# A change to a kernel

A Trainium2 kernel in raw Bass for eight cores. Each change is traced through the code before it is run; then its result is given, and at the end why.

## The inputs

From the reference program:

~~~python
D_MODEL = 1024
BATCH = 16
SEQ = 2048
DEPTH = 2
HEAD_DIM_A = 64
N_HEADS_A = 6
D_A = N_HEADS_A * HEAD_DIM_A
HEAD_DIM_B = 96
N_HEADS_B = 4
D_B = N_HEADS_B * HEAD_DIM_B
POOL_WINDOWS = (2, 4, 8, 16)
N_GROUPS_C = len(POOL_WINDOWS)
GROUP_DIM_C = 64
D_C = N_GROUPS_C * GROUP_DIM_C
D_MIX = D_A + D_B + D_C
D_IN = 2 * D_A + 2 * D_B + D_C
CONV_WIDTH = 31
CHUNK = 128
D_FF = ((8 * D_MODEL // 3 + 255) // 256) * 256
RMS_EPS = 1e-6
LN_EPS = 1e-5
kernel_name = "hybrid_conv_gmlp_pool_block"
def setup_inputs(seed: int = 0) -> dict:
    key = jax.random.key(seed)
    ks = jax.random.split(key, 20)
    n = lambda k, shape, s: jax.random.normal(k, shape, jnp.float32) * s
    L = DEPTH
    return {
        "x": n(ks[0], (BATCH, SEQ, D_MODEL), 1.0),
        "norm1_g": 1.0 + n(ks[1], (L, D_MODEL), 0.02),
        "w_in": n(ks[2], (L, D_MODEL, D_IN), D_MODEL ** -0.5),
        "conv_w": n(ks[3], (L, CONV_WIDTH, D_A), CONV_WIDTH ** -0.5),
        "conv_b": n(ks[4], (L, D_A), 0.01),
        "conv_ln_g": 1.0 + n(ks[5], (L, D_A), 0.02),
        "conv_ln_b": n(ks[6], (L, D_A), 0.01),
        "w_pw": n(ks[7], (L, D_A, D_A), D_A ** -0.5),
        "sg_ln_g": 1.0 + n(ks[8], (L, D_B), 0.02),
        "sg_ln_b": n(ks[9], (L, D_B), 0.01),
        "w_s": n(ks[10], (L, N_HEADS_B, CHUNK, CHUNK), CHUNK ** -0.5),
        "b_s": 1.0 + n(ks[11], (L, N_HEADS_B, CHUNK), 0.02),
        "w_pool": n(ks[12], (L, N_GROUPS_C, GROUP_DIM_C, GROUP_DIM_C), GROUP_DIM_C ** -0.5),
        "pool_scale": 1.0 + n(ks[13], (L, D_C), 0.02),
        "w_out": n(ks[14], (L, D_MIX, D_MODEL), D_MIX ** -0.5),
        "norm2_g": 1.0 + n(ks[15], (L, D_MODEL), 0.02),
        "w_gate_up": n(ks[16], (L, D_MODEL, 2 * D_FF), D_MODEL ** -0.5),
        "w_down": n(ks[17], (L, D_FF, D_MODEL), D_FF ** -0.5),
        "final_g": 1.0 + n(ks[18], (D_MODEL,), 0.02),
    }
~~~

## The kernel

This version passes the check below. Parts that the changes do not touch are left out, as marked.

~~~python
import numpy as np
import concourse.bass as bass
import concourse.mybir as mybir
from concourse.bass_utils import run_bass_kernel_spmd
F32 = mybir.dt.float32
BF16 = mybir.dt.bfloat16
AF = mybir.ActivationFunctionType
ALU = mybir.AluOpType
D = 1024
S = 2048
NT = 512
NJ = S // NT
NTC = S // 128
DA = 384
# ... lines 15 to 20 left out
CW = 31
ZH = 16
W = ZH + NT
NB = S // 32
NG = DA // 4
# ... lines 26 to 28 left out
CHUNKS = [(0, 6), (6, 6), (12, 6), (18, 4)]
LASTC = len(CHUNKS) - 1
# ... lines 31 to 40 left out
class Count:
    def __init__(self, nc, name, values, step=1):
        self.sem = nc.alloc_semaphore(name)
        self.step = step
        self.n = 0
        self.known = bool(values.get("complete"))
        self.values = values.setdefault(name, {})
    def up(self, *event):
        self.n += self.step
        self.values[event] = self.n
        return self.sem
    def at(self, *event):
        return self.values[event] if self.known else self.values.get(event, self.step)
# ... lines 54 to 70 left out
        return i, self.counts[name].sem, self.counts[name].at("bank", *prev)
# ... lines 72 to 76 left out
def build_pass(nseq, L, values):
    nc = bass.Bass("TRN2", target_bir_lowering=False)
    def din(name, shape):
        return nc.dram_tensor(name, list(shape), F32, kind="ExternalInput").ap()
    x_d = din("x", [nseq, S, D])
    norm1_g_d = din("norm1_g", [L, D])
    w_in_d = din("w_in", [L, D, DIN])
    conv_w_d = din("conv_w", [L, CW, DA])
# ... lines 85 to 91 left out
    b_s_d = din("b_s", [L, 4, 128])
    w_pool_d = din("w_pool", [L, 4, 64, 64])
    pool_scale_d = din("pool_scale", [L, DC])
    w_out_d = din("w_out", [L, D, D])
    norm2_g_d = din("norm2_g", [L, D])
    w_gu_d = din("w_gate_up", [L, D, 2 * DFF])
    w_down_d = din("w_down", [L, DFF, D])
    final_g_d = din("final_g", [D])
# ... lines 100 to 105 stand in the diff
        nbytes = int(np.prod(shape[1:])) * (4 if dt == F32 else 2)
        nbytes = (nbytes + 31) // 32 * 32
        c = cur if at is None else at
        off = c[0]
        c[0] += nbytes
        assert c[0] <= (top if at is None else at[1]), (name, c, top)
        return nc.alloc_sbuf_tensor_at(name, list(shape), dt, offset=off)
# ... lines 113 to 125 left out
    rsd = alloc("rsd", [128, 3, 16], F32)
# ... lines 127 to 134 left out
    rD = region(12288)
# ... lines 136 to 139 left out
    hT = alloc("hT", [128, NJ, 8, NT], BF16, rH())
# ... lines 141 to 145 left out
    cst[0] = alloc("c_lo", [128, 32, NG], F32, c)
# ... lines 147 to 149 left out
    w_out = alloc("w_out_sb", [128, 8, D], BF16, c)
    cA = [c[0], c[1]]
    yst = [alloc("yst%d" % i, [128, 4, DA], BF16, cA) for i in range(2)]
    ctk = [alloc("ct0", [128, 4, DA], F32, c), alloc("ct1", [128, 4, DA], F32, rC())]
# ... lines 154 to 159 stand in the diff
    ug = alloc("ug", [128, 3, NT], BF16, c)
    sg = [alloc("sg%d" % i, [128, DA], F32, rT(1536 * i)) for i in range(2)]
    junk = alloc("junk", [128, D], BF16, rD(1024))
# ... lines 163 to 174 left out
    hb_main = [alloc("hb%d" % i, [128, D], BF16, c) for i in range(4)]
# ... lines 176 to 183 left out
    hbB = alloc("hbB", [128, D], BF16, c)
# ... lines 185 to 198 left out
    pvst = [alloc("pvst%d" % i, [32, 128], F32, c) for i in range(L)]
    wlF = alloc("wlF", [128, L, NG], F32, c)
    bank = [nc.alloc_psum_tensor("bank%d" % i, [128, 512], F32) for i in range(8)]
    bankb = [b[:].bitcast(BF16) for b in bank]
    pe_ = Count(nc, "pe", values)
    dv_ = Count(nc, "dve", values)
    ac_ = Count(nc, "act", values)
    gp_ = Count(nc, "pool", values)
# ... lines 207 to 215 stand in the diff
    d_bs = Count(nc, "dma_bs", values, 16 * 6)
    d_cb = Count(nc, "dma_cb", values, 16 * 4)
    d_ws = Count(nc, "dma_ws", values, 16)
    d_gf = Count(nc, "dma_gf", values, 16)
    d_wag = Count(nc, "dma_wag", values, 16)
    d_wuvz = [Count(nc, "dma_wuvz%d" % i, values, 16) for i in range(3)]
# ... lines 222 to 232 stand in the diff
        if l > 0:
            return (s, l - 1)
        return (s - 1, L - 1) if s > 0 else None
    def next_of(s, l):
        if l + 1 < L:
# ... lines 238 to 251 stand in the diff
    def lead_of(s, l):
        return 4 if s == 0 and l == 0 else 10 if l > 0 else 5
    def late_fold(s, l):
        return s == 0 and l == 0
    def pvc(l, i):
        return pv[:, l, i:i + 1]
    def y_pieces(e, j, parts, sem):
        for b in parts:
            for c4 in range(4):
                i0 = 1 + 16 * j + b
                e.dma_start(out=pbuf[32 * c4:32 * c4 + 32, i0:i0 + 13:4, :],
                            in_=yst[j % 2][32 * b:32 * b + 32, :, c4 * NG:(c4 + 1) * NG]).then_inc(sem, 16)
# ... lines 264 to 271 stand in the diff
                (conv_ln_b_d[l], PV_LNB, 3), (pool_scale_d[l], PV_PS, 2), (sg_ln_g_d[l], PV_SGG, 3),
                (sg_ln_b_d[l], PV_SGB, 3)]
        for src, r0, nr in srcs:
            e.dma_start(out=pvst[l][r0:r0 + nr, :], in_=src.rearrange("(r c) -> r c", c=128)).then_inc(
                d_par[l].sem, 16)
    def tensor_engine(e):
        def group(*name):
            i, sem, v = BK.take(*name)
            if sem is not None:
# ... lines 281 to 287 left out
        def norm_tr(tag, tc):
            i = group("T", tag, tc)
            if hb_on_act(tag, tc):
                e.wait_ge(ac_.sem, ac_.at("hb", tag, tc))
            else:
                e.wait_ge(gp_.sem, gp_.at("hb", tag, tc))
            for k in range(8):
                ins = e.transpose(bankb[i][:, k * 128:(k + 1) * 128], hb_of(tag, tc)[:, k * 128:(k + 1) * 128], identb[:])
# ... lines 296 to 302 stand in the diff
                    e.wait_ge(d_wag.sem, d_wag.at(s, l))
                run(bank[i][:, 0:DA], [(hT[:, j, k, q * 128:(q + 1) * 128], w_ag[:, k, h * DA:(h + 1) * DA])
# ... lines 305 to 331 left out
        def fold_w(s, l):
            e.wait_ge(d_wo.sem, d_wo.at(s, l))
            e.wait_ge(ac_.sem, ac_.at("bank", "plT", s, l))
            for h in range(2):
# ... lines 336 to 340 left out
                for m in range(2):
                    i = group("wc", s, l, h, m)
                    run(bank[i][:], [(wplT[:, m, :], w_out[:, 6 + m, hc])]).then_inc(pe_.up("wc", s, l, h, m), 1)
        def spatial(s, l, j):
            e.wait_ge(ac_.sem, ac_.at("vn", s, l, j, 3))
# ... lines 346 to 352 left out
        def conv(s, l, n):
# ... lines 354 to 356 left out
            if n == 0:
                for j in range(NJ):
                    e.wait_ge(d_p[j].sem, d_p[j].at(s, l))
                e.wait_ge(d_ph.sem, d_ph.at(s, l))
# ... lines 361 to 401 left out
        def ya_tr(s, l, j):
            e.wait_ge(ac_.sem, ac_.at("cn", s, l, j, 3))
# ... lines 404 to 409 left out
        def out_proj(s, l, tc):
            j, q = tc // 4, tc % 4
            if q == 0:
# ... lines 413 to 419 stand in the diff
                    if n == 5 and q == 0 and h == 0:
                        e.wait_ge(ac_.sem, ac_.at("bank", "YA", s, l, j, 2))
                    ins = e.matmul(bank[i][:], hT[:, j, k, q * 128:(q + 1) * 128], w_out[:, k, h * 512:(h + 1) * 512],
                                   start=(n == 0), stop=(n == 7))
                ins.then_inc(pe_.up("wo", s, l, tc, h), 1)
        def gate_up(s, l, f, j):
            fp, half = f // 2, f % 2
            sl = fp % NRING
            fc = slice(half * 128, half * 128 + 128)
# ... lines 429 to 435 stand in the diff
                    pe_.up(nm, s, l, f, j), 1)
        def down(s, l, ci, tc):
            f0, nf = CHUNKS[ci]
            tok = slice(tc * 128, (tc + 1) * 128)
            if tc == 0:
                e.wait_ge(d_wd.sem, d_wd.at(s, l, ci))
            if tc % 4 == 0:
                e.wait_ge(dv_.sem, dv_.at("bank", "up", s, l, f0 + nf - 1, tc // 4))
# ... lines 444 to 465 left out
        for s, l in SL:
            t1 = (1, s, l)
            first = s == 0 and l == 0
            lead = lead_of(s, l)
            if first:
                for tc in range(4):
                    norm_tr(t1, tc)
# ... lines 473 to 475 left out
                for n in range(3, 7):
# ... lines 477 to 483 stand in the diff
                        taps(1, n)
                if first and tc == 6:
# ... lines 486 to 494 stand in the diff
            ya_tr(s, l, 0)
            spatial(s, l, NJ - 1)
            t2 = (2, s, l)
            for tc in range(NTC):
# ... lines 499 to 517 stand in the diff
                    for j in range(NJ):
                        for f in range(f0, f0 + nf):
                            gate_up(s, l, f, j)
# ... lines 521 to 527 stand in the diff
    def vector_engine(e):
        def norm_put(tag, tc):
            j, q = tc // 4, tc % 4
            if tag == (1, 0, 0) and tc == 8:
                e.wait_ge(d_ck.sem, d_ck.at("out"))
            g = pv[:, tag[2], (PV_G1 if tag[0] == 1 else PV_G2):][:, 0:8]
            e.wait_ge(pe_.sem, pe_.at("T", tag, tc))
            e.tensor_tensor(out=hT[:, j, :, q * 128:(q + 1) * 128],
# ... lines 536 to 541 stand in the diff
                if j >= 2:
                    e.wait_ge(d_p[j - 2].sem, d_p[j - 2].at(s, l))
                elif j == 0 and prev_of(s, l) is not None:
                    e.wait_ge(pe_.sem, pe_.at("dn", *prev_of(s, l), LASTC, NTC - 1, 1))
            e.wait_ge(ac_.sem, ac_.at("bank", "g", s, l, tc))
            e.wait_ge(pe_.sem, pe_.at("a", s, l, tc))
            e.tensor_tensor(out=yst[j % 2][:, q, :], in0=sg[tc % 2][:], in1=bank[BK("a", s, l, tc)][:, 0:DA],
                            op=ALU.mult).then_inc(BK.free("dve", "a", s, l, tc), 1)
        def ln_stats(buf, src, ready, done):
            for q in range(4):
                e.wait_ge(*ready(q))
                e.bn_stats(out=buf[:, q, 0:6], in_=src[:, q, :]).then_inc(dv_.up("bn", *done, q), 1)
# ... lines 554 to 559 left out
            e.tensor_scalar(out=buf[:, :, 9:10], in0=buf[:, :, 6:7], scalar1=-1.0, scalar2=None,
                            op0=ALU.mult).then_inc(dv_.up("st", *done), 1)
        def ln_v(s, l, j):
            if j > 0:
                e.wait_ge(ac_.sem, ac_.at("vn", s, l, j - 1, 3))
            elif prev_of(s, l) is not None:
                e.wait_ge(ac_.sem, ac_.at("vn", *prev_of(s, l), NJ - 1, 3))
            ln_stats(lnv, vg, lambda q: (ac_.sem, ac_.at("bank", "v", s, l, j, q)), ("lnv", s, l, j))
        def ln_a(s, l, j):
            e.wait_ge(d_ct[j].sem, d_ct[j].at(s, l))
            if j > 0:
                e.wait_ge(ac_.sem, ac_.at("cn", s, l, j - 1, 3))
            ln_stats(lna, ctk[j % 2], lambda q: (d_ct[j].sem, d_ct[j].at(s, l)), ("lna", s, l, j))
        def gate_b(s, l, j):
            for c in range(3):
                e.wait_ge(pe_.sem, pe_.at("s", s, l, j, c))
                out = hT[:, j, 3 + c, :].rearrange("p (q t) -> p q t", t=128)
                e.scalar_tensor_tensor(out=out, in0=bank[BK("s", s, l, j, c)][:].rearrange("p (q t) -> p q t", t=128),
                                       scalar=pvc(l, PV_SGG + c),
                                       in1=bT[:, c, :].unsqueeze(1).broadcast_to([128, 4, 128]),
                                       op0=ALU.mult, op1=ALU.add).then_inc(BK.free("dve", "s", s, l, j, c), 1)
            e.wait_ge(ac_.sem, ac_.at("bank", "u", s, l, j, 2))
            for c in range(3):
                e.wait_ge(dv_.sem, dv_.at("bank", "s", s, l, j, c))
                e.tensor_tensor(out=hT[:, j, 3 + c, :], in0=hT[:, j, 3 + c, :], in1=ug[:, c, :], op=ALU.mult).then_inc(
                    dv_.up("yb", s, l, j, c), 1)
        def conv_put(s, l, n):
# ... lines 587 to 593 left out
            src = bank[BK("cv", s, l, n)][:].rearrange("p (g b) -> p b g", b=NB)
# ... lines 595 to 603 left out
            e.wait_ge(ac_.sem, ac_.at("bank", "z", s, l, j, 1))
# ... lines 605 to 643 left out
            e.wait_ge(gp_.sem, gp_.at("rstd", tag, tc))
# ... lines 645 to 652 left out
        for i in range(2):
            e.wait_ge(d_wl[i].sem, d_wl[i].at())
        e.tensor_copy(out=wl4[:], in_=wlF[:]).then_inc(dv_.up("wl4"), 1)
        e.wait_ge(gp_.sem, gp_.at("identF"))
        e.wait_ge(gp_.sem, gp_.at("band0"))
        for c4 in range(4):
            ps = slice(32 * c4, 32 * c4 + 32)
            e.tensor_copy(out=band[ps, 33:65], in_=identF[ps, 32 * c4:32 * c4 + 32]).then_inc(dv_.up("band"), 1)
        def taps_put(l, n):
            w = min(5, 64 - 5 * n)
            e.wait_ge(pe_.sem, pe_.at("ck", l, n))
            e.tensor_copy(out=ck[l][:, 5 * n:5 * n + w, :].rearrange("p i g -> p (i g)"),
                          in_=bank[BK("ck", l, n)][:, 0:w * NG]).then_inc(BK.free("dve", "ck", l, n), 1)
# ... lines 666 to 680 left out
        e.wait_ge(dv_.sem, dv_.at("bank", "pv", 0))
# ... lines 682 to 688 left out
        for s, l in SL:
            t1 = (1, s, l)
            first = s == 0 and l == 0
            lead = lead_of(s, l)
            if first:
                for tc in range(4):
                    norm_put(t1, tc)
# ... lines 696 to 698 left out
            for tc in range(NTC):
# ... lines 700 to 706 stand in the diff
                        taps_put(1, n)
# ... lines 708 to 712 left out
            for j in range(NJ):
# ... lines 714 to 733 left out
                if j == NJ - 1:
                    ln_a(s, l, 1)
                pool_finals(s, l, j)
            gate_b(s, l, NJ - 1)
            t2 = (2, s, l)
            for tc in range(NTC):
                for h in range(2):
# ... lines 741 to 748 stand in the diff
                order = [(f, j) for f in range(f0, f0 + nf) for j in range(NJ)]
# ... lines 750 to 766 stand in the diff
                        if slot >= 4:
                            for h in range(2):
# ... lines 769 to 780 stand in the diff
                    for tc in range(NTC):
                        for h in range(2):
                            add_x(tc, h, "dn", s, l, ci, tc, h)
            if nx is None:
                final(s, 15)
    def scalar_engine(e):
        def square(tag, tc):
            kind = tag[0] % 3
            if tag[0] == 3:
                rest = hT[:, tc // 4, 2 * (tc % 4):2 * (tc % 4) + 2, :].rearrange("p k t -> p (k t)")
            elif edge(tag) and tc >= 7:
# ... lines 792 to 797 stand in the diff
                    e.wait_ge(pe_.sem, pe_.at("T", tag, hb_prev(tag, tc)))
# ... lines 799 to 805 stand in the diff
            if edge(tag) and tc >= 7:
                e.wait_ge(pe_.sem, pe_.at("T", tag, tc - 2))
            e.activation(out=hb_of(tag, tc)[:], in_=x[:, tc, :], func=AF.Copy,
                         scale=rsd[:, tag[0], tc:tc + 1]).then_inc(ac_.up("hb", tag, tc), 1)
# ... lines 810 to 815 stand in the diff
                e.wait_ge(dv_.sem, dv_.at("bank", "a", s, l, tc - 2))
            elif tc == 0:
                if prev_of(s, l) is not None:
                    e.wait_ge(pe_.sem, pe_.at("dn", *prev_of(s, l), LASTC, NTC - 1, 1))
# ... lines 820 to 835 left out
        def fold_w(s, l):
            for h in range(2):
                hc = slice(h * 512, (h + 1) * 512)
                e.wait_ge(pe_.sem, pe_.at("wa", s, l, h, 2))
                for ic in range(3):
                    e.activation(out=w_out[:, ic, hc], in_=bank[BK("wa", s, l, h, ic)][:], func=AF.Copy).then_inc(
                        BK.free("act", "wa", s, l, h, ic), 1)
                for m in range(2):
                    e.wait_ge(pe_.sem, pe_.at("wc", s, l, h, m))
                    e.activation(out=w_out[:, 6 + m, hc], in_=bank[BK("wc", s, l, h, m)][:], func=AF.Copy).then_inc(
                        BK.free("act", "wc", s, l, h, m), 1)
        def uvz(s, l, j):
            if j > 0:
                e.wait_ge(ac_.sem, ac_.at("vn", s, l, j - 1, 3))
# ... lines 850 to 857 left out
            if j > 0:
# ... lines 859 to 861 left out
                e.wait_ge(ac_.sem, ac_.at("zhalo", s, l, j))
# ... lines 863 to 877 left out
                e.wait_ge(dv_.sem, dv_.at("yb", s, l, j - 1, 2))
# ... lines 879 to 897 left out
        def expand(r):
            if r == 0:
                e.wait_ge(dv_.sem, dv_.at("stg0"))
                e.wait_ge(dv_.sem, dv_.at("bank", "ck", 0, 12))
# ... lines 902 to 905 left out
            e.activation(out=stg[r % 2][96:128, :, :, 96:128],
                         in_=ck[0][96:128, :, 24 * r:24 * r + 24].rearrange("p (s t) g -> p g s t", t=32),
                         func=AF.Copy).then_inc(ac_.up("xp", r), 1)
        def toe_write(r):
            e.wait_ge(dv_.sem, dv_.at("xp", r, 2))
            e.wait_ge(ac_.sem, ac_.at("xp", r))
# ... lines 912 to 914 left out
        def expand_later(n):
# ... lines 916 to 920 left out
            for c4 in range(4):
                ps = slice(32 * c4, 32 * c4 + 32)
                e.activation(out=stgC[n % 3][ps, :, :, 32 * c4:32 * c4 + 32],
                             in_=ckG[ps, :, 4 * n:4 * n + 4].rearrange("p (s t) g -> p g s t", t=32),
                             func=AF.Copy).then_inc(ac_.up("xp1", n, c4), 1)
        def taps_put(n):
            e.wait_ge(pe_.sem, pe_.at("ck", 1, n))
            e.activation(out=ck[1][:, 5 * n:5 * n + 5, :].rearrange("p i g -> p (i g)"),
                         in_=bank[BK("ck", 1, n)][:, 0:5 * NG], func=AF.Copy).then_inc(BK.free("act", "ck", 1, n), 1)
# ... lines 930 to 932 left out
        for s, l in SL:
            t1 = (1, s, l)
            first = s == 0 and l == 0
            if first:
# ... lines 937 to 941 left out
                hb_act(t1, 3)
# ... lines 943 to 946 left out
                sq_first(s, 5)
# ... lines 948 to 955 stand in the diff
                        sq_first(s, nt)
                        if hb_on_act(t1, nt):
                            hb_act(t1, nt)
# ... lines 959 to 963 left out
                if first and tc in (3, 6, 10, 13):
# ... lines 965 to 973 stand in the diff
            ya_put(s, l, 0)
            cn_apply(s, l, 1)
            t2 = (2, s, l)
            e.wait_ge(dv_.sem, dv_.at("yc", s, l, NJ - 1))
# ... lines 978 to 990 stand in the diff
            for ci, (f0, nf) in enumerate(CHUNKS):
                order = [(f, j) for f in range(f0, f0 + nf) for j in range(NJ)]
                if ci == LASTC:
                    order = [(f, j) for j in range(NJ) for f in range(f0, f0 + nf)]
                for f, j in order:
                    e.wait_ge(pe_.sem, pe_.at("gate", s, l, f, j))
                    if n >= 2:
                        e.wait_ge(dv_.sem, dv_.at("bank", "up", s, l, *hist[n - 2]))
                    hist.append((f, j))
# ... lines 1000 to 1021 stand in the diff
            e.wait_ge(ac_.sem, ac_.at("sq", tag, tc))
            e.tensor_scalar(out=rsd[:, kind, tc:tc + 1], in0=ssq[:, kind, tc:tc + 1], scalar1=RMS_EPS, scalar2=None,
                            op0=ALU.add).then_inc(gp_.up("ms", tag, tc), 1)
            e.wait_ge(gp_.sem, gp_.at("ms", tag, tc))
            e.tensor_tensor(out=rsd[:, kind, tc:tc + 1], in0=rsd[:, kind, tc:tc + 1], in1=mhalf[:, 0:1],
                            op=ALU.pow).then_inc(gp_.up("rstd", tag, tc), 1)
        def ln_scale(name, buf, s, l, j):
# ... lines 1029 to 1032 left out
            e.tensor_tensor(out=buf[:, :, 9:10], in0=buf[:, :, 9:10], in1=buf[:, :, 8:9],
                            op=ALU.mult).then_inc(gp_.up(name, s, l, j), 1)
        def hb_scale(tag, tc):
            rstd(tag, tc)
            if hb_on_act(tag, tc):
                return
            e.wait_ge(gp_.sem, gp_.at("rstd", tag, tc))
            if edge(tag) and tc >= 7:
                e.wait_ge(pe_.sem, pe_.at("T", tag, tc - 2))
            e.tensor_scalar(out=hb_of(tag, tc)[:], in0=x[:, tc, :], scalar1=rsd[:, tag[0], tc:tc + 1], scalar2=None,
                            op0=ALU.mult).then_inc(gp_.up("hb", tag, tc), 1)
# ... lines 1044 to 1052 left out
        def load_pw(s, l):
            e.memset(wpl[:], 0.0).then_inc(gp_.up("wpl0", s, l), 1)
            e.dma_start(out=wpw[:], in_=w_pw_d[l].rearrange("(k p) c -> p k c", p=128)).then_inc(d_wpw.up(s, l), 16)
            e.wait_ge(gp_.sem, gp_.at("wpl0", s, l))
            d_wpl.up(s, l)
            for g in range(4):
                m, h = g // 2, g % 2
                e.dma_start(out=wpl[64 * h:64 * h + 64, m, 64 * h:64 * h + 64], in_=w_pool_d[l, g]).then_inc(
                    d_wpl.sem, 16)
        def y_half(s, l):
            e.wait_ge(dv_.sem, dv_.at("bank", "a", s, l, NTC - 1))
            d_ph.up(s, l)
            y_pieces(e, NJ - 1, (2, 3), d_ph.sem)
        def load_wout(s, l):
            d_wo.up(s, l)
            for k0, k1 in ((0, 3), (6, 8), (3, 6)):
# ... lines 1069 to 1074 stand in the diff
            d_ring[sl].up(s, l, fp)
            for t in range(2):
                e.dma_start(out=ring[sl][:, t], in_=wv[:, :, t * DFF + 256 * fp:t * DFF + 256 * fp + 256]).then_inc(
                    d_ring[sl].sem, 16)
        def load_wd(s, l, ci):
            f0, nf = CHUNKS[ci]
            e.dma_start(out=wd[:, 0:nf, :],
                        in_=w_down_d[l, f0 * 128:(f0 + nf) * 128, :].rearrange("(f p) n -> p f n", p=128)).then_inc(
                d_wd.up(s, l, ci), 16)
# ... lines 1084 to 1086 left out
        e.wait_ge(gp_.sem, gp_.at("band0"))
        e.affine_select(out=identF[:], in_=onesF[:], pattern=[[-1, 128]], compare_op=ALU.is_equal, fill=0.0, base=0,
# ... lines 1089 to 1094 stand in the diff
        for m in range(2):
            e.iota(invc[:, m, :], [[1, ZH]], base=1, channel_multiplier=0,
                   allow_small_or_imprecise_dtypes=True).then_inc(gp_.up("iota"), 1)
        e.wait_ge(gp_.sem, gp_.at("mhalf"))
        for s, l in SL:
            t1 = (1, s, l)
            pr = prev_of(s, l)
            if pr is None:
                for tc in range(0, 4, 2):
                    rstd(t1, tc)
                    rstd(t1, tc + 1)
                    e.wait_ge(gp_.sem, gp_.at("rstd", t1, tc))
                    e.tensor_scalar(out=hb_of(t1, tc)[:], in0=x[:, tc, :], scalar1=rsd[:, 1, tc:tc + 1], scalar2=None,
                                    op0=ALU.mult).then_inc(gp_.up("hb", t1, tc), 1)
                load_ws(s, l)
                e.memset(pbuf[:, 0, :], 0.0).then_inc(gp_.up("pad", s, l), 1)
                for tc in range(4, 9):
                    hb_scale(t1, tc)
                load_win_uvz(s, l)
                for tc in range(9, NTC):
                    hb_scale(t1, tc)
            else:
# ... lines 1117 to 1123 stand in the diff
                    e.wait_ge(pe_.sem, pe_.at("T", t1, NTC - 1))
# ... lines 1125 to 1131 stand in the diff
                    e.wait_ge(d_out[i].sem, d_out[i].at(s - 1, NTC - 2 + i))
            e.memset(zc[:, :, 0:ZH], 0.0).then_inc(gp_.up("zhalo", s, l), 1)
            e.affine_select(out=wsT[:], in_=wsT[:], pattern=[[0, 4], [1, 128]], compare_op=ALU.is_ge, fill=0.0, base=0,
                            channel_multiplier=-1).then_inc(gp_.up("wsT", s, l), 1)
# ... lines 1136 to 1141 stand in the diff
                ln_scale("lnv", lnv, s, l, j)
# ... lines 1143 to 1159 stand in the diff
                e.wait_ge(d_ct[3].sem, d_ct[3].at(s, l))
                load_win_uvz(*nx)
                if l + 1 < L and s == 0:
                    e.wait_ge(ac_.sem, ac_.at("cn", s, l, NJ - 1, 3))
# ... lines 1164 to 1166 left out
                else:
                    load_win_ag(*nx)
            for ci, (f0, nf) in enumerate(CHUNKS):
                if ci < LASTC:
                    for fp in range(f0 // 2, (f0 + nf) // 2):
                        if fp + NRING < NFP:
# ... lines 1173 to 1193 stand in the diff
                e.wait_ge(d_tw[n // 6 % 2].sem, d_tw[n // 6 % 2].at(n // 6))
            if s == 0 and l > 0 and n == 0:
# ... lines 1196 to 1201 left out
        def y_move(s, l, j):
            e.wait_ge(dv_.sem, dv_.at("bank", "a", s, l, 4 * j + 3))
            d_p[j].up(s, l)
            y_pieces(e, j, (0, 1, 2, 3) if j < NJ - 1 else (0, 1), d_p[j].sem)
# ... lines 1206 to 1213 stand in the diff
            for b in range(4):
                for c4 in range(4):
                    i0 = 16 * (j % 2) + b
                    e.dma_start(out=ctk[j % 2][32 * b:32 * b + 32, :, c4 * NG:(c4 + 1) * NG],
                                in_=cst[j // 2][32 * c4:32 * c4 + 32, i0:i0 + 13:4, :]).then_inc(d_ct[j].sem, 16)
        def b_load(s, l):
            d_bs.up(s, l)
            for c, r0, n, h in BSROWS:
                e.dma_start(out=bT[r0:r0 + n, c, :], in_=b_s_d[l, h].partition_broadcast(n)).then_inc(d_bs.sem, 16)
            d_cb.up(s, l)
            for c4 in range(4):
                e.dma_start(out=cbT[32 * c4:32 * c4 + 32, :],
# ... lines 1226 to 1239 stand in the diff
                e.wait_ge(pe_.sem, pe_.at("dn", *pr, LASTC, NTC - 1, 1))
# ... lines 1241 to 1255 stand in the diff
                c_move(s, l, j)
            if l + 1 < L and s == 0:
# ... lines 1258 to 1260 left out
                for n in range(24):
                    e.wait_ge(ac_.sem, ac_.at("xp1", n, 3))
                    e.dma_start(out=toe_d[1, n], in_=stgC[n % 3][:].rearrange("p g s t -> p (g s t)")).then_inc(
                        d_tw1[n % 3].up(n), 16)
            if l + 1 == L:
                e.wait_ge(ac_.sem, ac_.at("cn", s, l, NJ - 1, 3))
                e.dma_start(out=gFB[:], in_=final_g_d.partition_broadcast(128)).then_inc(d_gf.up(s), 16)
                for tc in range(NTC):
                    e.wait_ge(dv_.sem, dv_.at("fin", s, tc))
# ... lines 1270 to 1276 stand in the diff
        block.tensor(tensor_engine)
# ... lines 1278 to 1283 left out
    values = {}
# ... lines 1285 to 1309 left out
~~~

## The check

Each version is built for the chip and then run in the instruction-level simulator with its race detector on. The run must end, and the outputs must be finite and agree with the reference within bounds. A version can fail by a data race, a semaphore race, a deadlock, NaN or inf, wrong values, a read of memory that it has not written, or a refusal by the build. The simulator fills memory that was never written with NaN and refuses most reads of bytes that still belong to an earlier tile.

## Change 1, to the kernel above

~~~diff
--- before.py
+++ after.py
@@ -100,6 +100,7 @@
     out_d = nc.dram_tensor("out", [nseq, S, D], F32, kind="ExternalOutput").ap()
     toe_d = nc.dram_tensor("toe_scratch", [L, 24, 128, 1024], BF16).ap()
     ck_d = nc.dram_tensor("ck_scratch", [L, 128, 64 * NG], BF16).ap()
+    wo_d = nc.dram_tensor("wo_scratch", [L, 128, 8 * D], BF16).ap()
     top = nc.sbuf_top
     cur = [(nc.sbuf_base + 31) // 32 * 32]
     def alloc(name, shape, dt, at=None):
@@ -154,6 +155,9 @@
     wsT = alloc("wsT", [128, 4, 128], BF16, c)
     cbT = alloc("cbT", [128, NG], F32, c)
     act = alloc("act", [128, 6, S], BF16, rA())
+    gB = alloc("gB", [128, D], F32, rD(8192))
+    c = rD()
+    hb_more = [alloc("hbm%d" % i, [128, D], BF16, c) for i in range(4)]
     c = rD()
     vg = alloc("vg", [128, 4, DB], F32, c)
     vn = alloc("vn", [128, 4, DB], BF16, c)
@@ -207,9 +211,10 @@
     counts = {"pe": pe_, "dve": dv_, "act": ac_, "pool": gp_}
     BK = Banks(values, counts)
     d_x = [Count(nc, "dma_x%d" % i, values, 16) for i in range(NTC)]
+    d_x0 = [Count(nc, "dma_x_first%d" % i, values, 16) for i in range(NTC)]
     d_out = [Count(nc, "dma_out%d" % i, values, 16) for i in range(2)]
     d_par = [Count(nc, "dma_par%d" % l, values, 16 * 7) for l in range(L)]
-    d_wl = [Count(nc, "dma_wl%d" % i, values, 16 * 2) for i in range(2)]
+    d_wl = [Count(nc, "dma_wl%d" % i, values, 16 * 4) for i in range(2)]
     d_tw = [Count(nc, "dma_toewr%d" % i, values, 16) for i in range(2)]
     d_tw1 = [Count(nc, "dma_toewr1_%d" % i, values, 16) for i in range(3)]
     d_ck = Count(nc, "dma_ck", values, 16)
@@ -222,11 +227,14 @@
     d_wpw = Count(nc, "dma_wpw", values, 16)
     d_wpl = Count(nc, "dma_wpl", values, 16 * 4)
     d_wo = Count(nc, "dma_wo", values, 16 * 3)
+    d_wf = [Count(nc, "dma_wfold%d" % i, values, 16) for i in range(2)]
     d_p = [Count(nc, "dma_p%d" % i, values, 16 * (16 if i < NJ - 1 else 8)) for i in range(NJ)]
     d_ph = Count(nc, "dma_p_half", values, 16 * 8)
     d_ct = [Count(nc, "dma_ct%d" % i, values, 16 * 16) for i in range(NJ)]
     d_toe = [Count(nc, "dma_toe%d" % i, values, 16) for i in range(NTOE)]
     d_ring = [Count(nc, "dma_ring%d" % i, values, 32) for i in range(NRING)]
+    d_g = Count(nc, "dma_g", values, 16)
+    d_h = [Count(nc, "dma_h%d" % i, values, 16) for i in range(8)]
     d_wd = Count(nc, "dma_wd", values, 16)
     SL = [(s, l) for s in range(nseq) for l in range(L)]
     def prev_of(s, l):
@@ -238,14 +246,20 @@
             return (s, l + 1)
         return (s + 1, 0) if s + 1 < nseq else None
     def hb_of(tag, tc):
+        if tag[0] == 2:
+            return (hb_main + hb_more)[tc % 8]
         return hb_edge[tc % 2] if edge(tag) else hb_main[tc % 4]
     def hb_prev(tag, tc):
         back = 2 if edge(tag) else 4
         return tc - back if tc >= back else None
     def edge(tag):
         return tag[0] == 1 and tag[2] == 0 and tag[1] > 0
+    def by_dma(tag):
+        return tag[0] == 2 or tag[0] == 1 and tag[2] > 0
+    def hb_ring(tag):
+        return 8 if tag[0] == 2 else 4
     def hb_on_act(tag, tc):
-        return tc % 2 == 1 if tag[0] == 1 else tc % 4 == 3
+        return tc % 2 == 1
     def conv_at(s, l, j, kind, i):
         table = CONV_AT_FIRST if s == 0 and l == 0 else CONV_AT
         return table.index((j, kind, i)) if (j, kind, i) in table else None
@@ -264,8 +278,12 @@
     def wl_load(e, i):
         d_wl[i].up()
         for c4 in (2 * i, 2 * i + 1):
-            e.dma_start(out=wlF[32 * c4:32 * c4 + CW, :, :],
-                        in_=conv_w_d[:, :, c4 * NG:(c4 + 1) * NG].rearrange("l k g -> k l g")).then_inc(d_wl[i].sem, 16)
+            for k0, k1 in ((0, 16), (16, CW)):
+                e.dma_start(out=wlF[32 * c4 + k0:32 * c4 + k1, :, :],
+                            in_=conv_w_d[:, k0:k1, c4 * NG:(c4 + 1) * NG].rearrange("l k g -> k l g")).then_inc(
+                    d_wl[i].sem, 16)
+    def x_load(e, s, tc):
+        e.dma_start(out=x[:, tc, :], in_=x_d[s, tc * 128:(tc + 1) * 128, :]).then_inc((d_x if s else d_x0)[tc].up(s), 16)
     def par_load(e, l):
         d_par[l].up()
         srcs = [(norm1_g_d[l], PV_G1, 8), (norm2_g_d[l], PV_G2, 8), (conv_ln_g_d[l], PV_LNG, 3),
@@ -296,7 +314,11 @@
             ins.then_inc(pe_.up("T", tag, tc), 1)
         def ag(s, l, tc):
             j, q = tc // 4, tc % 4
-            e.wait_ge(dv_.sem, dv_.at("bank", "T", (1, s, l), tc))
+            if not by_dma((1, s, l)):
+                e.wait_ge(dv_.sem, dv_.at("bank", "T", (1, s, l), tc))
+            elif q == 0:
+                for i in range(tc, tc + 4):
+                    e.wait_ge(d_h[i % 8].sem, d_h[i % 8].at((1, s, l), i))
             for h, nm in enumerate(("a", "g")):
                 i = group(nm, s, l, tc)
                 if tc == 0 and h == 0:
@@ -413,7 +435,10 @@
                 e.wait_ge(dv_.sem, dv_.at("yb", s, l, j, 2))
                 e.wait_ge(dv_.sem, dv_.at("yc", s, l, j))
                 if j == 0:
-                    e.wait_ge(ac_.sem, ac_.at("bank", "wc", s, l, 1, 1))
+                    if s == 0:
+                        e.wait_ge(ac_.sem, ac_.at("bank", "wc", s, l, 1, 1))
+                    else:
+                        e.wait_ge(d_wf[1].sem, d_wf[1].at(s, l))
             for h in range(2):
                 i = group("wo", s, l, tc, h)
                 for n, k in enumerate((3, 4, 5, 6, 7, 0, 1, 2)):
@@ -429,7 +454,8 @@
             if j == 0 and half == 0:
                 e.wait_ge(d_ring[sl].sem, d_ring[sl].at(s, l, fp))
             if f == 0:
-                e.wait_ge(dv_.sem, dv_.at("bank", "T", (2, s, l), 4 * j + 3))
+                for i in range(4 * j, 4 * j + 4):
+                    e.wait_ge(d_h[i % 8].sem, d_h[i % 8].at((2, s, l), i))
             for t, nm in enumerate(("gate", "up")):
                 i = group(nm, s, l, f, j)
                 run(bank[i][:], [(ring[sl][:, t, k, fc], hT[:, j, k, :]) for k in range(8)]).then_inc(
@@ -477,7 +503,7 @@
                     taps(1, n)
             for tc in range(NTC):
                 ag(s, l, tc)
-                if tc + lead < NTC:
+                if tc + lead < NTC and not by_dma(t1):
                     norm_tr(t1, tc + lead)
                 if first and tc < 2:
                     for n in range(7 + 3 * tc, 10 + 3 * tc):
@@ -486,9 +512,9 @@
                     pv_tr(1)
                 if tc == 14:
                     prep_s(s, l)
-                    if not late_fold(s, l):
+                    if s == 0 and not late_fold(s, l):
                         prep_w(s, l)
-            if not late_fold(s, l):
+            if s == 0 and not late_fold(s, l):
                 fold_w(s, l)
             for j in range(NJ):
                 uvz(s, l, j)
@@ -499,19 +525,12 @@
                 out_proj(s, l, tc)
                 if tc % 4 == 2 and tc + 2 < NTC:
                     ya_tr(s, l, tc // 4 + 1)
-                if tc >= 3:
-                    norm_tr(t2, tc - 3)
             nx = next_of(s, l)
             for ci, (f0, nf) in enumerate(CHUNKS):
                 if ci < LASTC:
                     for f in range(f0, f0 + nf):
                         for j in range(NJ):
                             gate_up(s, l, f, j)
-                            if f == 0 and j == 0:
-                                norm_tr(t2, 13)
-                            if f == 0 and j == 1:
-                                norm_tr(t2, 14)
-                                norm_tr(t2, 15)
                     for tc in range(NTC):
                         down(s, l, ci, tc)
                 else:
@@ -521,7 +540,7 @@
                             slot = 4 * j + f - f0
                             if slot >= 4:
                                 down(s, l, ci, slot - 4)
-                            if nx is not None and slot >= 16 - lead_of(*nx):
+                            if nx is not None and nx[1] == 0 and slot >= 16 - lead_of(*nx):
                                 norm_tr((1,) + nx, slot - 16 + lead_of(*nx))
                     for q in range(4):
                         down(s, l, ci, 12 + q)
@@ -536,6 +555,15 @@
                             in0=bankb[BK("T", tag, tc)].rearrange("p (k t) -> p k t", t=128),
                             in1=g.unsqueeze(2).broadcast_to([128, 8, 128]), op=ALU.mult).then_inc(
                 BK.free("dve", "T", tag, tc), 1)
+        def hb_g(tag, tc):
+            if tc == 0:
+                e.wait_ge(d_g.sem, d_g.at(tag))
+            n = hb_ring(tag)
+            if tc >= n:
+                e.wait_ge(d_h[(tc - n) % 8].sem, d_h[(tc - n) % 8].at(tag, tc - n))
+            e.wait_ge(gp_.sem, gp_.at("rstd", tag, tc))
+            e.scalar_tensor_tensor(out=hb_of(tag, tc)[:], in0=x[:, tc, :], scalar=rsd[:, tag[0], tc:tc + 1], in1=gB[:],
+                                   op0=ALU.mult, op1=ALU.mult).then_inc(dv_.up("hb", tag, tc), 1)
         def glu(s, l, tc):
             j, q = tc // 4, tc % 4
             if q == 0:
@@ -700,7 +728,9 @@
                 glu(s, l, tc)
                 if l == 0 and s > 0 and tc < 4:
                     final(s - 1, 12 + tc)
-                if tc + lead < NTC:
+                if by_dma(t1) and tc < 2:
+                    hb_g(t1, 14 + tc)
+                if tc + lead < NTC and not by_dma(t1):
                     norm_put(t1, tc + lead)
                 if first and tc < 2:
                     for n in ((8,), (10, 12))[tc]:
@@ -741,8 +771,10 @@
                     add_x(tc, h, "wo", s, l, tc, h)
                 if tc in (2, 6):
                     ln_a(s, l, tc // 4 + 2)
-                if tc >= 3:
-                    norm_put(t2, tc - 3)
+                if tc >= 2:
+                    hb_g(t2, tc - 2)
+            hb_g(t2, 14)
+            hb_g(t2, 15)
             nx = next_of(s, l)
             n = 0
             for ci, (f0, nf) in enumerate(CHUNKS):
@@ -750,17 +782,14 @@
                 if ci == LASTC:
                     order = [(f, j) for j in range(NJ) for f in range(f0, f0 + nf)]
                 for f, j in order:
+                    if s == 0 and f == 0 and j == 0:
+                        e.wait_ge(d_wf[0].sem, d_wf[0].at(s, l))
                     e.wait_ge(ac_.sem, ac_.at("bank", "gate", s, l, f, j))
                     e.wait_ge(pe_.sem, pe_.at("up", s, l, f, j))
                     e.tensor_tensor(out=act[:, f - f0, j * NT:(j + 1) * NT], in0=tt_[n % 2][:],
                                     in1=bank[BK("up", s, l, f, j)][:], op=ALU.mult).then_inc(
                         BK.free("dve", "up", s, l, f, j), 1)
                     n += 1
-                    if f == 0 and j == 0:
-                        norm_put(t2, 13)
-                    if f == 0 and j == 1:
-                        norm_put(t2, 14)
-                        norm_put(t2, 15)
                     if ci == LASTC:
                         fi = f - f0
                         slot = 4 * j + fi
@@ -769,12 +798,16 @@
                                 add_x(slot - 4, h, "dn", s, l, ci, slot - 4, h)
                         if l + 1 == L and slot >= 5:
                             final(s, slot - 5)
-                        if nx is not None and slot >= 16 - lead_of(*nx):
+                        if l + 1 < L and slot >= 6:
+                            hb_g((1,) + nx, slot - 6)
+                        if nx is not None and nx[1] == 0 and slot >= 16 - lead_of(*nx):
                             norm_put((1,) + nx, slot - 16 + lead_of(*nx))
                 if ci == LASTC:
                     for tc in range(12, NTC):
                         for h in range(2):
                             add_x(tc, h, "dn", s, l, ci, tc, h)
+                        if l + 1 < L:
+                            hb_g((1,) + nx, tc - 2)
                         if l + 1 == L and (tc == 12 or nx is None):
                             final(s, tc - 1)
                 if ci < LASTC:
@@ -792,6 +825,14 @@
                 rest = junk[:]
                 if tc > 7:
                     e.wait_ge(ac_.sem, ac_.at("sq", tag, tc - 1))
+            elif tag[0] == 2:
+                rest = hb_of(tag, tc)[:]
+                if tc >= 8:
+                    e.wait_ge(d_h[tc % 8].sem, d_h[tc % 8].at(tag, tc - 8))
+            elif by_dma(tag):
+                rest = hbB[:]
+                if tc > 0:
+                    e.wait_ge(ac_.sem, ac_.at("sq", tag, tc - 1))
             else:
                 rest = hb_of(tag, tc)[:]
                 if hb_prev(tag, tc) is not None:
@@ -799,7 +840,7 @@
             e.activation(out=rest, in_=x[:, tc, :], func=AF.Square, scale=1.0 / 32.0,
                          accum_out=ssq[:, kind, tc:tc + 1]).then_inc(ac_.up("sq", tag, tc), 1)
         def sq_first(s, tc):
-            e.wait_ge(d_x[tc].sem, d_x[tc].at(s))
+            e.wait_ge((d_x if s else d_x0)[tc].sem, (d_x if s else d_x0)[tc].at(s))
             square((1, s, 0), tc)
         def hb_act(tag, tc):
             e.wait_ge(gp_.sem, gp_.at("rstd", tag, tc))
@@ -810,6 +851,11 @@
         def last_square(s, l, tc):
             e.wait_ge(dv_.sem, dv_.at("bank", "dn", s, l, LASTC, tc, 1))
             square((1, s, l + 1) if l + 1 < L else (3, s, 0), tc)
+        def h_move(tag, tc):
+            j, q = tc // 4, tc % 4
+            e.wait_ge(dv_.sem, dv_.at("hb", tag, tc))
+            e.dma_start(out=hT[:, j, :, q * 128:(q + 1) * 128], in_=hb_of(tag, tc)[:], transpose=True).then_inc(
+                d_h[tc % 8].up(tag, tc), 16)
         def sig(s, l, tc):
             e.wait_ge(pe_.sem, pe_.at("g", s, l, tc))
             if tc >= 2:
@@ -948,8 +994,8 @@
                 hb_act(t1, 5)
             for tc in range(NTC):
                 sig(s, l, tc)
-                if l > 0 and tc == 0:
-                    hb_act(t1, 15)
+                if by_dma(t1) and tc < 3:
+                    h_move(t1, 13 + tc)
                 if l == 0:
                     nt = tc + (6 if first else 7)
                     if nt < NTC:
@@ -965,9 +1011,9 @@
                     toe_write((3, 6, 10, 13).index(tc))
                 if tc == 14:
                     prep_s(s, l)
-                    if not late_fold(s, l):
+                    if s == 0 and not late_fold(s, l):
                         prep_w(s, l)
-            if not late_fold(s, l):
+            if s == 0 and not late_fold(s, l):
                 fold_w(s, l)
             for j in range(NJ):
                 uvz(s, l, j)
@@ -978,13 +1024,14 @@
             for tc in range(NTC):
                 e.wait_ge(dv_.sem, dv_.at("bank", "wo", s, l, tc, 1))
                 square(t2, tc)
-                if tc > 0 and hb_on_act(t2, tc - 1):
-                    hb_act(t2, tc - 1)
+                if tc >= 3:
+                    h_move(t2, tc - 3)
                 if tc in (4, 8):
                     cn_apply(s, l, tc // 4 + 1)
                 if tc % 4 == 2 and tc + 2 < NTC:
                     ya_put(s, l, tc // 4 + 1)
-            hb_act(t2, 15)
+            for tc in range(13, NTC - 1):
+                h_move(t2, tc)
             nx = next_of(s, l)
             n = 0
             hist = []
@@ -1000,22 +1047,24 @@
                     e.activation(out=tt_[n % 2][:], in_=bank[BK("gate", s, l, f, j)][:], func=AF.Silu).then_inc(
                         BK.free("act", "gate", s, l, f, j), 1)
                     n += 1
+                    if n == 1:
+                        h_move(t2, NTC - 1)
                     if l + 1 < L and s == 0 and 4 <= n - 1 < 28:
                         expand_later(n - 5)
                     if ci == LASTC:
                         slot = 4 * j + f - f0
                         if slot >= 4:
                             last_square(s, l, slot - 4)
-                        if l + 1 < L and slot >= 5 and hb_on_act((1,) + nx, slot - 5):
-                            hb_act((1,) + nx, slot - 5)
+                        if l + 1 < L and slot >= 7:
+                            h_move((1,) + nx, slot - 7)
                         if l + 1 == L and nx is not None and slot >= 9:
                             sq_first(s + 1, slot - 9)
                             if hb_on_act((1,) + nx, slot - 9):
                                 hb_act((1,) + nx, slot - 9)
             for tc in range(12, NTC):
                 last_square(s, l, tc)
-                if l + 1 < L and tc < 15 and hb_on_act((1,) + nx, tc - 1):
-                    hb_act((1,) + nx, tc - 1)
+                if l + 1 < L:
+                    h_move((1,) + nx, tc - 3)
     def gpsimd_engine(e):
         def rstd(tag, tc):
             kind = tag[0] % 3
@@ -1069,6 +1118,9 @@
                 e.dma_start(out=w_out[:, k0:k1, :],
                             in_=w_out_d[l, k0 * 128:k1 * 128, :].rearrange("(k p) n -> p k n", p=128)).then_inc(
                     d_wo.sem, 16)
+        def load_g(tag):
+            src = norm1_g_d if tag[0] == 1 else norm2_g_d
+            e.dma_start(out=gB[:], in_=src[tag[2]].partition_broadcast(128)).then_inc(d_g.up(tag), 16)
         def load_ring(s, l, fp):
             sl = fp % NRING
             wv = w_gu_d[l].rearrange("(k p) c -> p k c", p=128)
@@ -1089,6 +1141,8 @@
                         channel_multiplier=1).then_inc(gp_.up("identF"), 1)
         e.wait_ge(gp_.sem, gp_.at("identF"))
         e.tensor_copy(out=identb[:], in_=identF[:]).then_inc(gp_.up("identb"), 1)
+        for tc in range(4, NTC):
+            x_load(e, 0, tc)
         e.memset(stg[1][:].rearrange("p g s t -> p (g s t)").bitcast(F32), 0.0).then_inc(gp_.up("stg1"), 1)
         e.memset(mhalf[:], -0.5).then_inc(gp_.up("mhalf"), 1)
         e.memset(onesb[:], 1.0).then_inc(gp_.up("onesb"), 1)
@@ -1117,7 +1171,11 @@
                 e.wait_ge(pe_.sem, pe_.at("dn", *pr, LASTC, NTC - 1, 1))
                 e.memset(pbuf[:, 0, :], 0.0).then_inc(gp_.up("pad", s, l), 1)
                 load_ws(s, l)
-                load_wout(s, l)
+                if s == 0:
+                    load_wout(s, l)
+                else:
+                    e.wait_ge(d_wf[0].sem, d_wf[0].at(0, l))
+                    e.dma_start(out=w_out[:].rearrange("p k n -> p (k n)"), in_=wo_d[l]).then_inc(d_wf[1].up(s, l), 16)
                 if l == 0:
                     for tc in range(7, NTC):
                         hb_scale(t1, tc)
@@ -1125,7 +1183,8 @@
                 elif s == 0:
                     for i in range(3):
                         e.wait_ge(d_tw1[i].sem, d_tw1[i].at(21 + i))
-                load_pw(s, l)
+                if s == 0:
+                    load_pw(s, l)
             e.wait_ge(ac_.sem, ac_.at("bank", "ws", s, l))
             if l == 0 and s > 0:
                 for i in range(2):
@@ -1136,6 +1195,8 @@
             y_half(s, l)
             if pr is None:
                 e.wait_ge(ac_.sem, ac_.at("xp", 3))
+                e.wait_ge(d_p[NJ - 1].sem, d_p[NJ - 1].at(s, l))
+                e.wait_ge(d_ph.sem, d_ph.at(s, l))
                 load_pw(s, l)
                 load_wout(s, l)
             for j in range(3):
@@ -1143,17 +1204,20 @@
             ln_scale("lna", lna, s, l, 0)
             ln_scale("lnv", lnv, s, l, 3)
             ln_scale("lna", lna, s, l, 1)
+            e.wait_ge(dv_.sem, dv_.at("yb", s, l, NJ - 1, 2))
+            t2 = (2, s, l)
+            load_g(t2)
             e.wait_ge(d_ct[0].sem, d_ct[0].at(s, l))
             e.wait_ge(d_ct[1].sem, d_ct[1].at(s, l))
             for fp in range(NRING):
                 load_ring(s, l, fp)
-            e.wait_ge(dv_.sem, dv_.at("yb", s, l, NJ - 1, 2))
-            load_wd(s, l, 0)
-            t2 = (2, s, l)
             for tc in range(NTC):
-                hb_scale(t2, tc)
+                rstd(t2, tc)
                 if tc in (2, 6):
                     ln_scale("lna", lna, s, l, tc // 4 + 2)
+            for tc in range(8, NTC):
+                e.wait_ge(d_h[tc % 8].sem, d_h[tc % 8].at(t2, tc))
+            load_wd(s, l, 0)
             nx = next_of(s, l)
             if nx is not None:
                 e.wait_ge(d_ct[2].sem, d_ct[2].at(s, l))
@@ -1173,21 +1237,21 @@
                             e.wait_ge(pe_.sem, pe_.at("up", s, l, 2 * fp + 1, NJ - 1))
                             load_ring(s, l, fp + NRING)
                     e.wait_ge(pe_.sem, pe_.at("dn", s, l, ci, NTC - 1, 1))
+                    if ci + 1 == LASTC and l + 1 < L:
+                        load_g((1,) + nx)
                     load_wd(s, l, ci + 1)
                     if ci == 0 and l + 1 < L and s == 0:
                         e.wait_ge(ac_.sem, ac_.at("xp1", 23, 3))
                         load_win_ag(*nx)
             if l + 1 < L:
                 for tc in range(NTC):
-                    hb_scale((1,) + nx, tc)
+                    rstd((1,) + nx, tc)
             else:
                 for slot in range(4, 20):
                     rstd((3, s, 0), slot - 4)
                     if nx is not None and 9 <= slot < 16:
                         hb_scale((1,) + nx, slot - 9)
     def sync_engine(e):
-        def x_load(s, tc):
-            e.dma_start(out=x[:, tc, :], in_=x_d[s, tc * 128:(tc + 1) * 128, :]).then_inc(d_x[tc].up(s), 16)
         def toe_load(s, l, n):
             sl = n % NTOE
             if s == 0 and l == 0 and n % 6 == 0:
@@ -1206,8 +1270,9 @@
         def c_move(s, l, j):
             if j == 0:
                 e.wait_ge(dv_.sem, dv_.at("bank", "cv", s, l, NCV - 1))
-            if j == 1:
+            if j == 1 and s == 0:
                 e.wait_ge(ac_.sem, ac_.at("bank", "wc", s, l, 1, 1))
+                e.dma_start(out=wo_d[l], in_=w_out[:].rearrange("p k n -> p (k n)")).then_inc(d_wf[0].up(s, l), 16)
             if j >= 2:
                 e.wait_ge(ac_.sem, ac_.at("cn", s, l, j - 2, 3))
             d_ct[j].up(s, l)
@@ -1226,14 +1291,13 @@
                             in_=conv_b_d[l, c4 * NG:(c4 + 1) * NG].partition_broadcast(32)).then_inc(d_cb.sem, 16)
         e.wait_ge(dv_.sem, dv_.at("wl0"))
         wl_load(e, 0)
-        for tc in range(12):
-            x_load(0, tc)
+        for tc in range(4):
+            x_load(e, 0, tc)
+        par_load(e, 1)
+        b_load(0, 0)
         e.wait_ge(dv_.sem, dv_.at("bank", "ck", 1, 12))
         e.wait_ge(ac_.sem, ac_.at("bank", "ck", 1, 11))
         e.dma_start(out=ck_d[1], in_=ck[1][:].rearrange("p i g -> p (i g)")).then_inc(d_ck.up("out"), 16)
-        for tc in range(12, NTC):
-            x_load(0, tc)
-        par_load(e, 1)
         for s, l in SL:
             pr = prev_of(s, l)
             if pr is not None:
@@ -1241,15 +1305,16 @@
                 b_load(s, l)
             y_move(s, l, 0)
             y_move(s, l, 1)
-            if pr is None:
-                b_load(s, l)
             y_move(s, l, 2)
             if l == 0 and s > 0:
                 e.wait_ge(pe_.sem, pe_.at("T", (1, s, l), NTC - 1))
             e.wait_ge(dv_.sem, dv_.at("bank", "a", s, l, NTC - 1))
+            if pr is None:
+                y_move(s, l, 3)
             for n in range(NTOE):
                 toe_load(s, l, n)
-            y_move(s, l, 3)
+            if pr is not None:
+                y_move(s, l, 3)
             for n in range(NTOE, 24):
                 toe_load(s, l, n)
             for j in range(NJ):
@@ -1270,7 +1335,7 @@
                     e.dma_start(out=out_d[s, tc * 128:(tc + 1) * 128, :], in_=ost[tc % 2][:]).then_inc(
                         d_out[tc % 2].up(s, tc), 16)
                     if s + 1 < nseq:
-                        x_load(s + 1, tc)
+                        x_load(e, s + 1, tc)
         for i in range(2):
             e.wait_ge(d_out[i].sem, d_out[i].at(nseq - 1, NTC - 2 + i))
     with nc.Block() as block:
~~~

### Trace

1. Hunks in order.
   - `wo_d`: DRAM scratch, [L,128,8192] BF16.
   - `gB` at `rD(8192)`; `hb_more`, four tiles from `rD()`.
   - New `d_x0`, `d_wf`, `d_g`, `d_h`; `d_wl` step 64.
   - `hb_of` gives a ring of 8 for tag 2; `by_dma`, `hb_on_act` change.
   - `wl_load` split in two; `x_load` shared, using `d_x0` for sequence 0.
   - PE: `ag` and `gate_up` wait on `d_h`; `out_proj` waits on `d_wf[1]` for s>0; transposes go for tag 2 and for tag 1 with l>0; fold only at s=0.
   - DVE: `hb_g`; first `act` write waits on `d_wf[0]`.
   - ACT: `h_move` transposing DMA into `hT`; new scratch for `square`.
   - Pool: x loads 4..15, `load_g`, w_out reload, later `load_wd`, `rstd` only.
   - Sync: order of b_load, par_load and y_move(3); `c_move` stores w_out.

2. Space in rD: 12288 bytes. gB is 1024×4 = 4096, so 8192..12288. Four `hb_more` at 2048 fill 0..8192. vg 6144, vn 3072 and ug 3072 cover the same 12288. No overflow. A full `wd` chunk is 6×1024×2 = 12288 bytes; its placement is left out, and the old wait on "yb" before `load_wd` fits rD, so rD is assumed.

3. Counts. `wl_load(i)`: two c4 times two halves, four DMAs of 16, equal to 64; rows 0..16 and 16..31 cover CW. `d_x0[tc]` is raised once, from sync (0..3) or Pool (4..15); `d_x` only from sync for s>0. `sq_first` picks by the same test. These close.

4. gB lifetime, tag 2. `load_g(t2)` follows the wait on "yb", j=NJ-1, c=2. The last ug read is that very instruction; vn's last read is the PE spatial matmul that DVE waited for through "s". `hb_g` at tc=0 waits `d_g`. The overwrite by `load_wd(s,l,0)` follows waits on `d_h` for tc 8..15, and `h_move(15)` waits "hb" 15, after DVE's last gB read. Ordered.

5. gB lifetime, tag 1. Does the load hit live `wd`? It follows `pe_.at("dn", s, l, ci, NTC - 1, 1)` with ci=2, and the last chunk has nf=4, so `load_wd` writes only 4×2048 = 8192 bytes, 0..8192. gB is free until the next layer's vn and ug. Its last reads are `hb_g(t1,14)` and `(15)` after glu 0 and 1. PE's `ag` at tc=12 needs `d_h` for 12..15 before uvz follows in PE order. Closed.

6. Tag 2 ring. tc=0: `square` writes hb_main[0], Pool computes rstd, DVE `hb_g(0)` overwrites after "rstd", ACT moves it at tc=3. Middle tc=8: `square` waits `d_h[0]` at (t2,0), issued by ACT at tc=3; `hb_g(8)` waits the same. Last: `h_move(15)` comes after the first Silu; that needs gate (0,0), hence only tokens 0..3. Pool waits for `d_h` 15 before `load_wd`, but the ring loads are already issued and gate_up does not need wd. No cycle. ACT writes into hb_more[0] at tc=4 only after "wo" 4 on DVE, behind gate_b and the spatial matmuls, so vg and vn are dead.

7. `d_h` values: tc and tc+8 share a semaphore. Two in flight? For tag 2, `hb_g(8)` waits for move 0. For tag 1 the ring is 4, so move 8 follows move 4, which follows move 0. From tag 2 to the next tag, PE's f=0 gates waited for all 16 moves and DVE's "up" wait carries that; from tag 1 to tag 2, PE's `ag` waited for all 16 moves and the waits on PE's later increments carry that. Each full count is awaited, as the Trainium skill's DMA page on semaphore increments requires.

8. hT hazards. In out_proj, ACT's `h_move` at tc comes after the wait on "wo" tc and writes only columns of token tile tc-3, whose out_proj is complete. In the last chunk `order` is j outer; `h_move` 0 at slot 7 writes j=0, whose gates were slots 0..3. Slot 11 writes tile 4 (j=1, slots 4..7); slot 15 writes tile 8 (j=2, slots 8..11). ACT has waited for a later gate each time. Moves 9..12 follow `last_square` 12..15; tile 12 (j=3) then follows all gates. Safe.

9. Tag 1 loop. DVE slot 6 does `hb_g(0)`; rstd 0 comes from the square at ACT slot 4, behind DVE's dn 0 at slot 4. ACT slot 7 moves it. DVE slot 10, tile 4, waits move 0, issued at slot 7. DVE's tail does 10..13, then 14 and 15 after glu 0 and 1; ACT moves 13, 14, 15 after sig 0, 1, 2. glu(1) needs sig(1), ahead of h_move(14) in ACT. No cycle. `square` now uses hbB, serialised by its own "sq"; hbB's neighbours in memory are left out.

10. Transpose legality. BF16, 128 partitions, SBUF destination, issued from ACT. The Trainium skill's DMA page on DMA transpose allows this, and its warning about two transposing streams does not bite: every transpose comes from ACT's queue. Row k*128+p of the transposed [1024,128] must land at partition p, block k. How the builder maps [128,8,128] from [128,1024] is not printed; the shape is the natural blocking.

11. w_out scratch. `c_move` j=1 at s=0 waits "wc" (1,1), ACT's last fold copy, and rows 3..5 were covered by `d_wo` in PE's fold. The store must end before w_out's bytes are reused: DVE's first `act` write waits `d_wf[0]`. Could the ring loads overlap w_out? They already ran beside out_proj's reads of w_out, so no. Later loads follow "dn", behind that DVE wait. For s>0 Pool waits `d_wf[0]` at (0,l), loads after the previous "dn", and PE waits `d_wf[1]`. RAW through DRAM is ordered.

12. Dropped wc wait for s>0. ct1 in rC was guarded against the fold buffers, which no longer run then; "cv" on the last conv is awaited at j=0. Waits on removed "T" names: the printed ones sit under `l == 0`. Hidden lines could still name a removed event; none printed does.

13. Startup order. `b_load(0,0)` and `par_load(1)` now precede the "ck" waits, and x tiles 12..15, now on Pool, no longer stand behind them. Would an overlay of bT, cbT or x with setup buffers break? Most of those allocations are left out. Nothing printed puts x or bT over setup buffers; the `d_ck` wait at norm_put tc=8 suggests ck[1] lies in hT. Not decidable further. Pool's new wait on `d_p[3]` and `d_ph` before `load_pw` is met: y_half is issued earlier on Pool, y_move(3) now precedes the toe loads on sync. No cycle.

14. Weighing. No printed line gives a fault. The riskiest access is the move into `hT` during the last chunk, closed by ACT's wait on "gate" with j outer; then gB over wd's tail, closed by nf=4. Residual risk lies in the early loads over unseen overlays and the hbB scratch. The forecast is a pass.

Verdict before the run: it passes the check (chance of passing: 73 in 100).

### Result

The version passed the check. It also gave the right result on a Trainium2 chip.

## Why change 1 passed

A near version failed with a semaphore race:

~~~text
SemaphoreRace: Activation (I-21273) waits for semaphore $177 dma_h0 >= 16, which can be met by Activation (I-21243) (incremented it to 16) and also by Activation (I-21271) (incremented it to 32): on hardware the wait may pass after either.
~~~

From that version to this one (the hunks that bear on the fault; 3 others are left out):

~~~diff
--- before.py
+++ after.py
@@ -235,5 +235,5 @@
     d_ring = [Count(nc, "dma_ring%d" % i, values, 32) for i in range(NRING)]
     d_g = Count(nc, "dma_g", values, 16)
-    d_h = [Count(nc, "dma_h%d" % i, values, 16) for i in range(4)]
+    d_h = [Count(nc, "dma_h%d" % i, values, 16) for i in range(8)]
     d_wd = Count(nc, "dma_wd", values, 16)
     SL = [(s, l) for s in range(nseq) for l in range(L)]
@@ -561,5 +561,5 @@
             n = hb_ring(tag)
             if tc >= n:
-                e.wait_ge(d_h[tc % 4].sem, d_h[tc % 4].at(tag, (tc - n) // 4))
+                e.wait_ge(d_h[(tc - n) % 8].sem, d_h[(tc - n) % 8].at(tag, tc - n))
             e.wait_ge(gp_.sem, gp_.at("rstd", tag, tc))
             e.scalar_tensor_tensor(out=hb_of(tag, tc)[:], in0=x[:, tc, :], scalar=rsd[:, tag[0], tc:tc + 1], in1=gB[:],
@@ -829,5 +829,5 @@
                 rest = hb_of(tag, tc)[:]
                 if tc >= 8:
-                    e.wait_ge(d_h[tc % 4].sem, d_h[tc % 4].at(tag, tc // 4 - 2))
+                    e.wait_ge(d_h[tc % 8].sem, d_h[tc % 8].at(tag, tc - 8))
             elif by_dma(tag):
                 rest = hbB[:]
@@ -856,5 +856,5 @@
             e.wait_ge(dv_.sem, dv_.at("hb", tag, tc))
             e.dma_start(out=hT[:, j, :, q * 128:(q + 1) * 128], in_=hb_of(tag, tc)[:], transpose=True).then_inc(
-                d_h[q].up(tag, j), 16)
+                d_h[tc % 8].up(tag, tc), 16)
         def sig(s, l, tc):
             e.wait_ge(pe_.sem, pe_.at("g", s, l, tc))
~~~

The likeliest place to break was the completion count of the transposing moves. Tag 2 has an eight-slot ring, so `h_move` for tile 4 can be issued while the move of tile 0 is still in flight: `hb_g` waits only from tile 8 on.

The near version used four semaphores and `d_h[q].up(tag, j)`, so tiles 0 and 4 shared `dma_h0`, counting to 16 and 32. In `square` at tc=8, ACT has already issued moves 0 to 4, and the old wait asks `dma_h0 >= 16`. The message names that pattern: I-21243 reaches 16, I-21271 reaches 32, and I-21273 waits for 16. The names likely stand for move 0, move 4 and that wait in the first tag-2 pass.

The deciding rule is in the message and in the Trainium skill's DMA page on semaphore increments: sixteen completions mixed from two DMAs in flight do not show that the first one landed.

Here `d_h[tc % 8].up(tag, tc)` pairs tiles 0 and 8. `hb_g` for tile 8 waits `d_h[(tc - n) % 8].at(tag, tc - n)` before its "hb" event, which move 8 needs, so move 0 is complete before move 8 is issued. With tag 1's ring of four, move 8 follows move 4, which follows move 0.

The trace in hindsight. The forecast was right. Step 7 decided it: it asked whether tc and tc+8 can be in flight on one semaphore and closed that with the ring waits for both ring lengths, and between tags with PE's f=0 gate waits and DVE's "up" wait after tag 2 and PE's `ag` waits after tag 1; step 6 had traced the wait at tc=8.

Steps 2, 9 and 13 rested on left-out lines: the placement of `wd`, the neighbours of `hbB`, and the setup overlays. Step 12 left open hidden lines naming a removed event. The pass settles these for the simulated run, and step 10's doubt about the three-dimensional transpose destination. The separate chip run gave the right result too.

To carry over. When a DMA ring gets deeper, check each wait for an earlier count on a shared completion semaphore: the later move's increments must be ordered after that wait or after the increments it counted. Semaphores that cover the ring together with its reuse waits, or a wait for the earlier full count before the later issue, give that order.
